# A change to a kernel

A Trainium2 kernel in Tile. Each change is traced through the code before it is run; then its result is given, and at the end why.

## The inputs

From the reference program:

~~~python
D_MODEL = 1024
BATCH = 1
SEQ = 1024
DEPTH = 2
GRID_W = 64
CTX_LEN = 256
EPS = 1e-6
POOL_WINDOWS = (2, 4, 8, 16)
POOL_GROUP = D_MODEL // 16
POOL_WIDTH = len(POOL_WINDOWS) * POOL_GROUP
DIFF_HEAD_DIM = 64
DIFF_V_DIM = 2 * DIFF_HEAD_DIM
DIFF_HEADS = (D_MODEL - POOL_WIDTH) // DIFF_V_DIM
DIFF_WIDTH = DIFF_HEADS * DIFF_V_DIM
QK_WIDTH = DIFF_HEADS * 2 * DIFF_HEAD_DIM
EVEN_IN_WIDTH = POOL_WIDTH + 2 * QK_WIDTH + DIFF_WIDTH
SPLIT_IDX = [POOL_WIDTH, POOL_WIDTH + QK_WIDTH, POOL_WIDTH + 2 * QK_WIDTH]
KV_START = POOL_WIDTH + QK_WIDTH
Q_BLOCK = 128
ROPE_THETA = 10000.0
ROPE_AXIS_PAIRS = DIFF_HEAD_DIM // 4
CHUNK = 128
SG_WIDTH = 2 * D_MODEL
SG_GROUPS = 8
SG_GROUP_DIM = SG_WIDTH // SG_GROUPS
FFN_HIDDEN = 4 * D_MODEL
kernel_name = 'hybrid_pool_diffattn_sgmlp_prefix_dit'
_first_inputs = setup_inputs
_narrow_inputs = setup_inputs
~~~

The reference program's inputs, by name, type and shape:

~~~text
x: float32 [1, 1024, 1024]
c: float32 [1, 1024]
ctx: float32 [1, 256, 1024]
c_ctx: float32 [1024]
ada_w: float32 [2, 1024, 6144]
ada_b: float32 [2, 6144]
norm_mix_g: float32 [2, 1024]
norm_ffn_g: float32 [2, 1024]
ffn_w1: float32 [2, 1024, 4096]
ffn_w2: float32 [2, 4096, 1024]
ev_w_in: float32 [1, 1024, 2560]
ev_w_out: float32 [1, 1024, 1024]
pool_w: float32 [1, 4, 64, 64]
pool_scale: float32 [1, 256]
q_norm_g: float32 [1, 64]
k_norm_g: float32 [1, 64]
lam_q1: float32 [1, 64]
lam_k1: float32 [1, 64]
lam_q2: float32 [1, 64]
lam_k2: float32 [1, 64]
sub_norm_g: float32 [1, 128]
od_w_in: float32 [1, 1024, 4096]
sg_ln_g: float32 [1, 2048]
sg_ln_b: float32 [1, 2048]
sg_w: float32 [1, 8, 128, 128]
sg_b: float32 [1, 8, 128]
od_w_out: float32 [1, 2048, 1024]
~~~

## The kernel

This version passes the check below. Parts that the changes do not touch are left out, as marked.

~~~python
from contextlib import ExitStack, contextmanager
import numpy as np
import concourse.bass as bass
import concourse.tile as tile
from concourse import mybir
from concourse.masks import make_identity
F32 = mybir.dt.float32
F32R = mybir.dt.float32r
AF = mybir.ActivationFunctionType
ALU = mybir.AluOpType
AX = mybir.AxisListType
PSUM = bass.MemoryType.PSUM
DRAM = bass.MemoryType.DRAM
P = 128
D = 1024
SEQ = 1024
CTX = 256
NK = SEQ + CTX
HEADS = 6
FF = 4096
EPS = 1e-6
LAM_INIT = 0.2
NT = SEQ // P
KT = D // P
POOL_WIDTH = 256
QK = 768
SGW = 2048
# ... lines 28 to 33 left out
class Net:
# ... lines 35 to 38 left out
        self.B = {}
        self.w1_pre = []
        E = mybir.EngineType
# ... lines 42 to 44 left out
    def group(self, fn):
        fn()
        ready = []
        for p in self.pend:
            p[0] -= 1
            if p[0] <= 0:
                ready.append(p)
        self.pend = [p for p in self.pend if p[0] > 0]
        for p in ready:
            p[1]()
    def later(self, fn, delay=1):
        self.pend.append([delay, fn])
# ... lines 57 to 59 left out
    def name(self, s):
        self.n += 1
        return f"{s}_{self.n}"
    def w_tile(self, shape):
        return self.wpool.tile(shape, F32R, tag="w", name=self.name("w"))
    def stage(self, shape):
        return self.spool.tile(shape, F32, tag="s", name=self.name("s"))
    def xt(self, shape, dt=F32):
        return self.xpool.tile(shape, dt, tag="x", name=self.name("x"))
    def ps(self, shape):
        return self.pspool.tile(shape, F32, tag="mm", bufs=self.n_mm, name=self.name("ps"))
    def tr(self, shape):
        return self.pspool.tile(shape, F32, tag="tr", bufs=self.n_tr, name=self.name("tr"))
    def bank(self, shape, tag):
        return self.bpool.tile(shape, F32, tag=tag, bufs=1, name=self.name(tag))
    def small(self, shape, tag, bufs=4):
        return self.smalls.tile(shape, F32, tag=tag, bufs=bufs, name=self.name(tag))
    def split(self, hi, lo, src):
        nc = self.nc
        nc.scalar.copy(out=hi, in_=src)
        nc.vector.tensor_sub(lo, src, hi.bitcast(F32))
# ... lines 81 to 87 left out
    def load_split(self, src, shape, scale=None, mk=None):
        nc = self.nc
        mk = mk or self.w_tile
        raw = self.stage(shape)
        nc.sync.dma_start(out=raw, in_=src)
        if scale is not None:
            nc.vector.tensor_mul(raw, raw, scale)
        hi, lo = mk(shape), mk(shape)
        self.split(hi, lo, raw)
        return hi, lo
    def mm3(self, ps, a, b, first, last, more=False):
        nc = self.nc
        (ah, al), (bh, bl) = a, b
        nc.tensor.matmul(ps, ah, bh, start=first, stop=False, skip_group_check=more)
        nc.tensor.matmul(ps, ah, bl, start=False, stop=False, skip_group_check=more)
        nc.tensor.matmul(ps, al, bh, start=False, stop=last, skip_group_check=more)
    def ada_row(self, l, part):
        return self.ad_d[l, 2 * part:2 * part + 2, :].rearrange("(o a) n -> o (a n)", o=1).broadcast_to([P, 1024])
    def row_tile(self, src=None):
# ... lines 107 to 124 left out
    def ada_end(self, l, g, hf, acc, delay=3, mk=None):
# ... lines 126 to 143 left out
    def ada_gen(self, l, g, hf, eng):
        c0 = g * 2048 + hf * 1024
        acc, ts = None, []
        for k in range(KT):
# ... lines 148 to 156 left out
            ts = []
# ... lines 158 to 160 left out
    def ada_late(self, l, items):
        todo = [(g, hf, k) for g, hf in items for k in range(KT)]
        ts = []
        def load(g, hf, k):
            c0 = g * 2048 + hf * 1024
            t = self.ada_tile([P, 1024])
            self.nc.gpsimd.dma_start(out=t, in_=self.i["ada_w"][l, k * P:(k + 1) * P, c0:c0 + 1024])
            self.last_ada = self.nc.cur_bb.bb.instructions[-1]
            ts.append(t)
# ... lines 170 to 183 left out
    def ada_big(self, l, g):
        ts = {}
        def load(hf, q):
            c0 = g * 2048 + hf * 1024
            t = ts[hf, q] = self.big(self.h0, [P, 2, 1024], F32)
            self.nc.gpsimd.dma_start(out=t, in_=self.i["ada_w"][l, q * 256:(q + 1) * 256, c0:c0 + 1024].rearrange("(k p) n -> p k n", p=P))
        def add(hf, q, acc):
            for k in range(2):
                self.ada_add(acc, ts[hf, q][:, k], 2 * q + k)
            if q == 3:
                self.ada_end(l, g, hf, acc, 1 if hf else 4)
# ... lines 195 to 215 left out
        return self.rpool.tile(shape, F32, tag="row", name=self.name("ad"))
    def rstd(self, ss, scale, n=1, tag="rstd"):
# ... lines 218 to 222 left out
    def norm_tile(self, X, t, a, b, H, delay=2):
        nc = self.nc
        xt, t0 = X[t], (t % 4) * P
        nc.scalar.dma_start(out=self.x_d[t], in_=xt)
        ss = self.small([P, 1], "ss")
        h = self.stage([P, 1024])
        nc.scalar.activation(h, xt, AF.Square, accum_out=ss)
        r = self.rstd(ss, 1.0 / D)
        if t < NT - 1:
            h = xt
        nc.vector.scalar_tensor_tensor(out=h, in0=xt, scalar=r, in1=a, op0=ALU.mult, op1=ALU.mult)
        def trans():
            for g in range(2):
                ps = self.tr([P, 4, P])
                for k in range(4):
                    nc.tensor.transpose(out=ps[:, k, :], in_=h[:, (g * 4 + k) * P:(g * 4 + k + 1) * P], identity=self.ident)
                dh = H[0][g][:, :, t0:t0 + P]
                dl = H[1][g][:, :, t0:t0 + P]
                for k in range(4):
                    nc.scalar.activation(dh[:, k], ps[:, k], AF.Identity, bias=b[:, g, k:k + 1])
                for k in range(4):
                    nc.vector.scalar_tensor_tensor(out=dl[:, k], in0=ps[:, k], scalar=b[:, g, k:k + 1], in1=dh[:, k].bitcast(F32),
                                                   op0=ALU.add, op1=ALU.subtract)
        self.later(trans, delay)
    def build(self):
        tc, nc = self.tc, self.nc
        with ExitStack() as es:
            self.es = es
            E = es.enter_context
# ... lines 252 to 265 left out
            self.hid_d = self.dram.tile([FF // 256, P, 2, SEQ], F32, name="hid_d")
            self.x_d = self.dram.tile([NT, P, D], F32, name="x_d")
# ... lines 268 to 278 left out
            self.pspool = E(tc.tile_pool(name="ps3", bufs=4, space=PSUM, reuse_waits="tile"))
            self.h0 = E(tc.tile_pool(name="h0", bufs=1, reuse_waits="tile"))
            H, X = self.phase3()
            H, X = self.ffn(0, H, self.next_l1)
            self.w1_pre = []
            H, X = self.layer1(H)
            self.ffn(1, H, None)
    def new_h(self, c):
        p = self.h0 if c == 0 else self.h1
        return tuple([self.big(p, [P, 4, 512]) for _ in range(2)] for _ in range(2))
    def big(self, pool, shape, dt=F32R):
        return pool.tile(shape, dt, tag="h", bufs=4, name=self.name("h"))
# ... lines 291 to 293 left out
    def phase01(self):
        tc, nc, I = self.tc, self.nc, self.i
# ... lines 296 to 306 left out
        ps = self.tr([P, 40])
# ... lines 308 to 316 left out
        with ExitStack() as es:
            hp = es.enter_context(tc.tile_pool(name="p1h", bufs=1))
            H = [(hp.tile([P, KT, 512], F32R, name=f"hh{c}"), hp.tile([P, KT, 512], F32R, name=f"hl{c}")) for c in range(2)]
            XT = {}
            def xhat(src, key, t, n):
# ... lines 322 to 328 left out
                def scale(r):
# ... lines 330 to 334 left out
                def trans(eng=1):
                    o = (t * P) % n
                    for g in range(2):
# ... lines 338 to 340 left out
                        for k2 in range(2):
                            kk = g * 2 + k2 if n == 512 else g
                            dst = XT[key][kk]
# ... lines 344 to 351 left out
            A = const.tile([P, 2, KT], F32, name="acol")
            B = const.tile([P, 2, KT], F32, name="bcol")
# ... lines 354 to 360 left out
            wx = er.enter_context(tc.tile_pool(name="p1w", bufs=5, reuse_waits="tile", side="right"))
            w0, heads = [], []
# ... lines 363 to 365 left out
            first = [self.ps([P, 384]) for _ in range(4)]
            with tc.tile_pool(name="ada0", bufs=3, reuse_waits="tile", side="right") as ap:
                ada, xs, rr, rope = {}, [], [], []
                sq = ap.tile([P, D], F32, tag="sq", bufs=1, name="sq")
                def load(k):
                    ada[k] = []
                    for part in range(2):
                        t = ap.tile([P, KT, P], F32, tag="ad", name=self.name("ad")) if part else self.ada_tile([P, KT, P])
                        c0 = part * D + k * P
                        nc.sync.dma_start(out=t, in_=I["ada_w"][0, :, c0:c0 + P].rearrange("(k p) e -> p k e", p=P))
                        ada[k].append(t)
                def cols(k):
# ... lines 378 to 383 left out
                    R = ap.tile([P, 2, P], F32, tag="R", bufs=2, name=self.name("R"))
                    nc.scalar.copy(out=R, in_=ps)
                    ada[k] = R
                def gains(k):
                    R = ada[k]
# ... lines 389 to 392 left out
                def prods(k, tiles=range(4)):
                    hi, lo = w0[k // 2]
# ... lines 395 to 409 left out
            wt = w0
            for h in range(HEADS):
# ... lines 412 to 414 left out
                if h < HEADS - 1:
# ... lines 416 to 419 left out
                    wt = self.head_weights(h + 1, wx, kks=range(1 if h == HEADS - 3 else 3))
# ... lines 421 to 436 left out
    def misc_consts(self):
        nc, I, const = self.nc, self.i, self.const
# ... lines 439 to 442 left out
        ps = self.tr([P, 11])
# ... lines 444 to 455 left out
    def rope_tables(self):
        nc, I = self.nc, self.i
# ... lines 458 to 488 left out
    def head_weights(self, h, wx, wt=None, kks=range(4)):
        nc = self.nc
        wt = [] if wt is None else wt
        in_wx = (range(5), (7,), range(4), (0, 7), range(5), ())[h]
        src = self.i["ev_w_in"][0][:, POOL_WIDTH:].rearrange("(k p) (s e) -> p k s e", p=P, s=3)
        sh = [P, 2, 3 * P]
        for kk in kks:
            raw = self.stage([P, 2, 3, P])
            for k2 in range(2):
                nc.sync.dma_start(out=raw[:, k2], in_=src[:, 2 * kk + k2, :, h * P:(h + 1) * P])
            hi, lo = (wx.tile(sh, F32R, tag="wx", name=self.name("wx")) if i in in_wx else self.w_tile(sh) for i in (2 * kk, 2 * kk + 1))
# ... lines 500 to 502 left out
    def in_head(self, h, H, HC, tp, wt, ad, first):
        nc = self.nc
        def tok(c, i, st):
            t = c * 4 + i
            done = first and c == 0
            ps = first[i] if done else self.ps([P, 384])
            def main():
                for k in range(0 if done else KT):
                    hi, lo = wt[k // 2]
                    self.mm3(ps, (H[c][0][:, k, i * P:(i + 1) * P], H[c][1][:, k, i * P:(i + 1) * P]),
                             (hi[:, k % 2, :], lo[:, k % 2, :]), k == 0, k == KT - 1)
# ... lines 514 to 540 left out
        def ctok(i, st):
            ps = self.ps([P, 256])
            def main():
                for k in range(KT):
                    hi, lo = wt[k // 2]
                    self.mm3(ps, (HC[0][:, k, i * P:(i + 1) * P], HC[1][:, k, i * P:(i + 1) * P]),
                             (hi[:, k % 2, P:], lo[:, k % 2, P:]), k == 0, k == KT - 1)
# ... lines 548 to 569 left out
    def spill_q(self, h, c0, ps):
        o = self.xt([P, 2, 512], F32R)
        self.split(o[:, 0, :], o[:, 1, :], ps.rearrange("p i t -> p (i t)"))
        for c in range(2):
            dst = self.qt_d[h, c, :, :, c0:c0 + 512].rearrange("a p t -> p a t")
# ... lines 575 to 581 left out
    def pool_branch(self, H, then):
        nc, I = self.nc, self.i
        W = I["ev_w_in"][0]
        wt = [self.load_split(W[kk * 512:(kk + 1) * 512, 0:POOL_WIDTH].rearrange("(k p) e -> p k e", p=P), [P, 4, 256])
              for kk in range(2)]
        self.merged_raw = {}
        raw = self.stage([P, 2, P])
# ... lines 589 to 595 left out
        PAD = 8
        L = SEQ + 2 * PAD
        mid = slice(PAD, PAD + SEQ)
        for ct in range(2):
# ... lines 600 to 603 left out
            for c in range(2):
                ps = self.ps([P, 512])
                def main():
                    for k in range(KT):
                        hi, lo = wt[k // 4]
                        self.mm3(ps, (hi[:, k % 4, ct * P:(ct + 1) * P], lo[:, k % 4, ct * P:(ct + 1) * P]),
                                 (H[c][0][:, k, :], H[c][1][:, k, :]), k == 0, k == KT - 1)
# ... lines 611 to 677 left out
    def attention(self, ha, hb):
# ... lines 679 to 681 left out
        for s in range(n + 7):
# ... lines 683 to 712 left out
            more = q >= 2 and p in pairs
# ... lines 714 to 736 left out
    def head_load(self, h, hp, hd):
        nc = self.nc
        qs = hp.tile([P, 2, SEQ], F32R, tag="q", name=self.name("q"))
        ks = hp.tile([P, 2, 2, NK], F32R, tag="k", name=self.name("k"))
        v = hp.tile([P, NK], F32, tag="v", name=self.name("v"))
        hd[h] = {"q": qs, "k": ks, "v": v, "o": self.xt([P, NT, P]),
                 "z0": self.small([P, NT], "z0", 2), "ms": self.small([P, NT], "ms", 2)}
        yield
        nc.gpsimd.dma_start(out=qs, in_=self.qt_d[h].rearrange("c a p t -> (a p) c t"))
        yield
        for c in range(2):
            nc.gpsimd.dma_start(out=ks[:, c], in_=self.kt_d[h, c].rearrange("d p a t -> (d p) a t"))
            yield
        nc.sync.dma_start(out=v, in_=self.v_d[h])
        yield
# ... lines 752 to 759 left out
    def s_max(self, st, c, i):
        s = (slice(0, 512), slice(512, NK))[i]
        self.nc.vector.tensor_reduce(st["nm"][c][:, i:i + 1], st["s"][c][:, s], axis=AX.X, op=ALU.max, negate=True)
# ... lines 763 to 771 left out
    def combine(self, st, fast):
# ... lines 773 to 778 left out
        if fast:
            nc.vector.scalar_tensor_tensor(out=e0, in0=e1, scalar=cc, in1=e0, op0=ALU.mult, op1=ALU.add)
# ... lines 781 to 783 left out
    def wT(self, st, pair, g, act, wide):
# ... lines 785 to 796 left out
        dst = pair["pt"][g][:, 0:n, o:o + P]
        if act:
            nc.scalar.copy(out=dst, in_=ps[:, 0:n, :])
        else:
            nc.vector.tensor_copy(out=dst, in_=ps[:, 0:n, :])
    def pv(self, pair, k0, k1, last=False):
        nc = self.nc
        if k0 == 0:
            pair["ps"] = self.pspool.tile([P, 256], F32, tag="pv", bufs=1, name=self.name("pv"))
        for k in range(k0, k1):
            nc.tensor.matmul(pair["ps"], pair["h"]["v"][:, k * P:(k + 1) * P], pair["pt"][k // 4][:, k % 4, :],
                             start=(k == 0), stop=(k == NK // P - 1))
        if k1 == NK // P:
            pair["oT"] = self.tp.tile([P, 256], F32, tag="qn", name=self.name("oT"))
            (nc.vector.tensor_copy if last else nc.scalar.copy)(out=pair["oT"], in_=pair["ps"])
    def pair_out(self, pair):
        nc, hd, pr, oT = self.nc, pair["h"], pair["pr"], pair["oT"]
        o, ms = hd["o"], hd["ms"]
        ps = self.tr([P, 2, P])
# ... lines 816 to 823 left out
        zz = self.small([P, NT], "zz", 2)
        r = self.small([P, NT], "rr", 2)
        V, A = nc.vector, nc.scalar
        self.tail += [
            lambda: V.tensor_mul(zz, hd["z0"], hd["z0"]),
            lambda: V.tensor_scalar(zz, zz, EPS, 1.0, op0=ALU.mult, op1=ALU.mult),
            lambda: V.scalar_tensor_tensor(out=ms, in0=ms, scalar=1.0 / P, in1=zz, op0=ALU.mult, op1=ALU.add),
            lambda: A.activation(r, ms, AF.Ln),
            lambda: A.activation(r, r, AF.Exp, scale=-0.5),
            lambda: V.tensor_mul(ms, ms, r),
            lambda: V.tensor_mul(ms, ms, r),
            lambda: V.tensor_scalar(ms, ms, -0.5, 1.5, op0=ALU.mult, op1=ALU.add),
            lambda: V.tensor_mul(ms, ms, r),
        ]
        for i in range(4):
            w = slice(i * 2, i * 2 + 2)
            self.tail.append(lambda w=w: V.tensor_mul(o[:, w], o[:, w], ms[:, w].unsqueeze(2).broadcast_to([P, 2, P])))
    def tail_op(self):
        if self.tail:
            self.tail.pop(0)()
    def phase3(self):
        tc, nc, I = self.tc, self.nc, self.i
        H, X, M = [None, None], [], []
        g1b = self.row_tile(self.ada_row(0, 2))
        ad = self.ada_big(1, 0)
        next(ad)
        with tc.tile_pool(name="mgl", bufs=4, reuse_waits="tile") as ml, tc.tile_pool(name="mgh", bufs=12, reuse_waits="tile") as mh:
            for k in range(KT):
                hi, lo = ((mh if k < 6 else ml).tile([P, SEQ], F32R, tag="m", name=self.name("m")) for _ in range(2))
                for c in range(2):
                    s = slice(c * 512, (c + 1) * 512)
                    if k < 2:
                        self.split(hi[:, s], lo[:, s], self.merged_raw[k][:, s])
# ... lines 857 to 861 left out
                    nc.scalar.activation(hi[:, s], ps, AF.Copy, scale=self.gsub)
                    nc.vector.scalar_tensor_tensor(out=lo[:, s], in0=ps, scalar=self.gsub, in1=hi[:, s].bitcast(F32),
                                                   op0=ALU.mult, op1=ALU.subtract)
                M.append((hi, lo))
            for t in range(NT):
                x = self.xt([P, D])
                nc.scalar.dma_start(out=x, in_=I["x"][0, t * P:(t + 1) * P, :])
                X.append(x)
            for n in range(2):
                s = slice(n * 512, (n + 1) * 512)
                wt = []
                for kk in range(4):
                    src = I["ev_w_out"][0, kk * 256:(kk + 1) * 256, s].rearrange("(k p) e -> p k e", p=P)
                    wt.append(self.load_split(src, [P, 2, 512], scale=g1b[:, s].unsqueeze(1).broadcast_to([P, 2, 512])))
                if n == 1:
                    for _ in ad:
                        pass
                    a, b = self.rows_mod(I["norm_ffn_g"][0:1, :], 0, 3, 4)
                    H[0] = self.new_h(0)
                for t in range(NT):
                    ps = self.ps([P, 512])
                    def main():
                        for k in range(KT):
                            hi, lo = wt[k // 2]
                            self.mm3(ps, (M[k][0][:, t * P:(t + 1) * P], M[k][1][:, t * P:(t + 1) * P]),
                                     (hi[:, k % 2, :], lo[:, k % 2, :]), k == 0, k == KT - 1)
                    self.group(main)
                    nc.vector.tensor_add(X[t][:, s], X[t][:, s], ps)
                    if n == 0:
                        next(ad, None)
                    if n == 1 and t < 4:
                        self.norm_tile(X, t, a, b, H[0])
                    if n == 1 and t == 4:
                        self.w1_pre = [self.w1_load(0, 0, 0)]
        self.h1 = self.es.enter_context(self.tc.tile_pool(name="h1", bufs=1, reuse_waits="tile"))
        H[1] = self.new_h(1)
        with self.pinned(self.pe_pool[1:]):
            first = self.sums_first(H)
            for t in range(4, NT):
                self.norm_tile(X, t, a, b, H[1], delay=(t - 2) // 2)
                if t > 4:
                    next(first)
                if t == 5:
# ... lines 905 to 920 stand in the diff
            for g in range(2):
                if (ch, g) in B:
                    continue
                B[ch, g] = self.rpool.tile([P, 2, 512], F32, tag="row", name=self.name("T")) if ch and g else self.xt([P, 2, 512])
                s = slice(2 * ch, 2 * ch + 2)
                self.nc.gpsimd.tensor_add(B[ch, g], H[0][0][g][:, s].bitcast(F32), H[0][1][g][:, s].bitcast(F32))
                yield
    def sums(self, H):
        nc = self.nc
        f32 = lambda t, s=slice(None): t[:, s].bitcast(F32)
        T1, T2 = ([self.tp.tile([P, 4, 512], F32R, tag="T", name=self.name("T")) for _ in range(2)] for _ in range(2))
        T3, T4 = [], []
        self.T = (T1, T2, T3, T4)
        G, V = nc.gpsimd, nc.vector
        row = lambda: self.rpool.tile([P, 2, 512], F32, tag="row", name=self.name("T"))
        S = [slice(0, 2), slice(2, 4)]
        for _ in self.sums_first(H):
            pass
        B = self.B
        yield
        for ch in range(2):
            s = S[ch]
            t, t3, t4 = row(), B[ch, 0], B[ch, 1]
            b12, b22 = ([f32(H[1][i][g], s) for i in range(2)] for g in range(2))
            V.tensor_sub(t, b12[0], t3)
            V.tensor_add(t, t, b12[1])
            self.split(T1[0][:, s], T1[1][:, s], t)
            V.tensor_sub(t, b22[0], t)
            V.tensor_add(t, t, b22[1])
            yield
            G.tensor_sub(t3, t, t3)
            G.tensor_sub(t4, t4, t)
            self.split(T2[0][:, s], T2[1][:, s], t)
            yield
            for T, src in ((T3, t3), (T4, t4)):
                T.append([self.xt([P, 2, 512], F32R) for _ in range(2)])
                self.split(T[ch][0], T[ch][1], src)
            yield
# ... lines 959 to 965 left out
    def ffn1(self, l, H):
        nc = self.nc
        ops = self.sums(H)
        next(ops)
        self.B = {}
        w1 = self.w1_pre
        for f in range(len(w1), 4):
            w1.append(self.w1_load(l, 0, f))
        NP = FF // 256
        W = self.i["ffn_w1"][l]
        prep = self.pair_prep(W, 2)
        for n, (c, f) in enumerate(((0, 0), (0, 1), (0, 2), (1, 0), (1, 1), (0, 3), (1, 2), (1, 3))):
            ps = self.ps([P, 512])
            def main():
                for k in range(KT):
                    self.mm3(ps, (w1[f][0][:, k, :], w1[f][1][:, k, :]), self.hk(H, c, k), k == 0, k == KT - 1)
            self.group(main)
            o = self.half()
            self.sq_relu(o, ps)
            nc.sync.dma_start(out=self.hid_d[f // 2, :, f % 2, c * 512:(c + 1) * 512], in_=o)
            if n > 1:
                next(prep, None)
                next(ops, None)
        for g in (prep, ops):
            for _ in g:
                pass
        self.run_pairs(W, 2, NP, H, FfnPair)
        self.flush()
    def run_pairs(self, W, first, n, H, cls):
        state = {}
        if first not in self.pw:
            for _ in self.pair_prep(W, first):
                pass
        new = cls(self, first)
        new.load(0)
        new.load(1)
        for i in range(first, n + 1):
            nxt = self.pair_prep(W, i + 1) if i + 1 < n else iter(())
            with self.pinned(self.pin_engines[1:2] if i < n - 4 else ()):
                new = self.pair(i, i < n, i > first, H, state, nxt, new, cls if i + 1 < n else None)
    def pair_prep(self, W, i):
        nc = self.nc
        w = self.pw[i] = {}
        ra, rb = self.stage([P, 4, 256]), self.stage([P, 4, 256])
        for g, raw in enumerate((ra, rb)):
            nc.sync.dma_start(out=raw, in_=W[g * 512:(g + 1) * 512, i * 256:(i + 1) * 256].rearrange("(k p) f -> p k f", p=P))
        a11, a21, a12, a22 = ra[:, :, 0:P], ra[:, :, P:2 * P], rb[:, :, 0:P], rb[:, :, P:2 * P]
        def put(nm, src):
            t = self.w_tile([P, 2, 4, P])
            self.split(t[:, 0], t[:, 1], src)
            w[nm] = t
        G = nc.gpsimd
        put("a11", a11)
        yield
        put("a12", a12)
        yield
        put("a22", a22)
        G.tensor_add(a22, a21, a22)
        yield
        put("s1", a22)
        G.tensor_sub(a21, a11, a21)
        G.tensor_sub(a11, a22, a11)
        yield
        put("s2", a11)
        yield
        G.tensor_sub(a12, a12, a11)
        put("s3", a21)
        yield
        put("s4", a12)
        yield
    def product(self, ps, w, bk, first):
        def main():
            for k in range(4):
                self.mm3(ps, (w[:, 0, k, :], w[:, 1, k, :]), bk(k), first and k == 0, k == 3, not first)
        self.group(main)
    def pair(self, i, cur, old, H, state, nxt, n, cls):
        nc = self.nc
        V = nc.vector
# ... lines 1044 to 1048 left out
        o = state.pop("o", None)
        new = None
        if cur:
            n.A, n.w = self.ps([P, 512]), w
            state["o"] = n
            self.product(n.A, w["a11"], bk(0, 0), True)
            p1 = self.half()
            nc.scalar.copy(out=p1, in_=n.A)
            next(nxt, None)
        if old:
            self.product(o.A, o.w["a22"], tx(T4), False)
            o.act(1, 0, o.A, True)
        if cur:
            B = self.tr([P, 512])
            self.product(B, w["a12"], bk(0, 1), True)
            V.tensor_add(p1, p1, B)
            if old:
                n.mix(0, 0)
                n.act(0, 0, p1)
            next(nxt, None)
        if old:
            self.product(o.C, o.w["s4"], bk(1, 1), False)
            V.tensor_add(o.u, o.u, o.C)
            o.act(0, 1, o.u)
        if cur:
            self.product(n.A, w["s2"], tk(T2), False)
            n.u = self.half()
            nc.scalar.copy(out=n.u, in_=n.A)
            if not old:
                n.mix(0, 0)
                n.act(0, 0, p1)
            n.mix(1, 0)
            next(nxt, None)
            if cls:
                new = cls(self, i + 1)
                new.load(0)
            n.C = self.ps([P, 512])
            self.product(n.C, w["s1"], tk(T1), True)
            n.mix(1, 1)
            next(nxt, None)
            self.product(n.A, w["s3"], tx(T3), False)
            v = self.half()
            nc.scalar.copy(out=v, in_=n.A)
            V.tensor_add(v, v, n.C)
            n.act(1, 1, v)
            n.mix(0, 1)
            if new:
                new.load(1)
# ... lines 1097 to 1125 stand in the diff
            for t in ts:
# ... lines 1127 to 1141 stand in the diff
            for f in after:
                f()
            yield
        def sub(o, x, y, eng=G):
# ... lines 1146 to 1174 stand in the diff
            for k in range(4):
# ... lines 1176 to 1192 stand in the diff
                    bank[t] = self.ps([P, 512])
                self.block_mm(bank[t], op, t, not cont)
                if q is None:
                    if b == 0 and p == 0:
# ... lines 1197 to 1292 stand in the diff
        self.pw = {}
        with ExitStack() as es:
            op = lambda name, bufs=1: es.enter_context(tc.tile_pool(name=name, bufs=bufs, reuse_waits="tile"))
            self.tp = op("tt", 4)
            self.hp5 = op("t5", 5)
            with self.pinned(self.pe_pool):
                self.ffn1(l, H)
        with tc.tile_pool(name="hid", bufs=8, reuse_waits="tile") as hp, self.pinned(self.pe_pool):
            es = ExitStack()
            def usum(done=False):
                if done:
                    return es.close()
                up = es.enter_context(tc.tile_pool(name="us", bufs=4, reuse_waits="tile", side="right"))
                return [up.tile([P, 512], F32, tag="u", name=self.name("u")) for _ in range(4)]
            return self.ffn2(self.i["ffn_w2"][l], self.ada_row(l, 5), hp, nxt, self.pre_v, usum)
    def w1_load(self, l, j, f):
        c0 = j * 512 + f * P
        return self.load_split(self.i["ffn_w1"][l, :, c0:c0 + P].rearrange("(k p) f -> p k f", p=P), [P, KT, P])
    def next_l1(self):
        return self.rows_mod(self.i["norm_mix_g"][1:2, :], 1, 0, 1)
    def pre_v(self):
        self.es_wx = ExitStack()
# ... lines 1315 to 1321 stand in the diff
        return self.rows_mod(self.i["norm_ffn_g"][1:2, :], 1, 3, 4)
    def proj_weight(self, W, c0, kk, mk=None):
        return self.load_split(W[kk * 256:(kk + 1) * 256, c0:c0 + 512].rearrange("(k p) e -> p k e", p=P), [P, 2, 512], mk=mk)
    def proj(self, H, wt, t):
        c, o = t // 4, (t % 4) * P
        ps = self.ps([P, 512])
        def main():
            for k in range(KT):
                hi, lo = wt[k // 2]
                hh, hl = self.hk(H, c, k)
                self.mm3(ps, (hh[:, o:o + P], hl[:, o:o + P]), (hi[:, k % 2, :], lo[:, k % 2, :]), k == 0, k == KT - 1)
        self.group(main)
        return ps
    def layer1(self, H):
        tc, nc, I = self.tc, self.nc, self.i
        W = I["od_w_in"][0]
        mv, rs = self.mv, self.lnr
        self.pw = {}
        with ExitStack() as es, self.pinned(self.pe_pool):
            op = lambda name, bufs=1: es.enter_context(tc.tile_pool(name=name, bufs=bufs, reuse_waits="tile"))
            self.hp5 = op("t5", 5)
            bs = op("l1v").tile([P, NT, 4, 6], F32, name="bs")
            es_t = ExitStack()
            for j in range(4):
                if j == 1:
                    self.es_wx.close()
                    self.tp = es_t.enter_context(tc.tile_pool(name="tt", bufs=4, reuse_waits="tile"))
                    self.B = {}
                    ops = self.sums(H)
                wt = self.wv + [self.proj_weight(W, SGW + j * 512, kk) for kk in range(len(self.wv), 4)]
                self.wv = []
                for t in range(NT):
                    ps = self.proj(H, wt, t)
                    v = self.half()
                    nc.scalar.activation(v, ps, AF.Gelu)
                    nc.vector.bn_stats(out=bs[:, t, j, :], in_=v)
                    nc.scalar.dma_start(out=self.vv_d[t, j], in_=v)
                    if j == 1:
                        next(ops, None)
                    if j == 1 and t == 4:
                        for _ in ops:
                            pass
                        ad = self.ada_late(1, ((1, 0), (1, 1), (2, 0), (2, 1)))
                    for _ in range(2 if (j, t) > (1, 4) else 0):
                        next(ad, None)
                    if (j, t) == (3, 5):
                        for _ in ad:
                            pass
# ... lines 1370 to 1375 left out
            self.run_pairs(W, 0, SGW // 256, H, SgPair)
            es_t.close()
            return self.ffn2(I["od_w_out"][0], self.ada_row(1, 2), op("hid", 8), self.next_f1, self.pre_f1,
                             lambda done=False: None if done else [self.half() for _ in range(4)], True)
    def gate_consts(self):
        nc, I = self.nc, self.i
        ct = self.big(self.h1, [P, 2048], F32)
# ... lines 1383 to 1387 left out
        self.ubuf = self.big(self.h1, [P, 2, 2, 512], F32)
        nc.gpsimd.memset(self.ones, 1.0)
        raw = self.stage([P, 8, P])
        nc.sync.dma_start(out=raw, in_=I["sg_w"][0].rearrange("g m n -> m g n"))
        gb = self.stage([P, P])[0:32]
        for i, nm in enumerate(("sg_ln_g", "sg_ln_b")):
            nc.sync.dma_start(out=gb[16 * i:16 * i + 16], in_=I[nm].rearrange("o (f p) -> (o f) p", p=P))
        def trans():
            for h in range(2):
                ps = self.tr([P, 4, P])
                for g in range(4):
                    nc.tensor.transpose(out=ps[:, g, :], in_=raw[:, h * 4 + g, :], identity=self.ident)
# ... lines 1400 to 1403 left out
        self.later(trans, 2)
class FfnPair:
    def __init__(self, net, i):
        self.net, self.i = net, i
        self.hid = net.big(net.h1, [P, 2, SEQ], F32)
    def mix(self, q, c):
        pass
    def load(self, c):
        pass
    def act(self, q, c, src, psum=False):
        net, nc = self.net, self.net.nc
        out = self.hid[:, q, c * 512:(c + 1) * 512]
# ... lines 1416 to 1419 left out
        if (q, c) == (0, 1):
            nc.sync.dma_start(out=net.hid_d[self.i], in_=self.hid)
class SgPair:
# ... lines 1423 to 1429 left out
    def load(self, c):
        net, nc, i = self.net, self.net.nc, self.i
        v = self.v[c] = net.rpool.tile([P, 4, 256], F32, tag="row", name=net.name("v"))
        n0 = len(nc.cur_bb.bb.instructions)
        nc.sync.dma_start(out=v, in_=net.vv_d[c * 4:c * 4 + 4, i // 2, :, (i % 2) * 256:(i % 2) * 256 + 256].rearrange("t p e -> p t e"))
        net.order(nc.cur_bb.bb.instructions[n0:], net.last_ada)
        for b in range(4):
            t = c * 4 + b
            nc.scalar.activation(v[:, b], v[:, b], AF.Identity, scale=net.lnr[:, t:t + 1], bias=net.mv[:, t, 0:1])
    def bias(self):
        net, nc, i = self.net, self.net.nc, self.i
        ps = net.tr([P, 2, P])
# ... lines 1442 to 1447 left out
    def mix(self, q, c):
# ... lines 1449 to 1452 left out
        ps = net.tr([P, 4, P])
# ... lines 1454 to 1456 left out
        nc.vector.scalar_tensor_tensor(out=out, in0=ps, scalar=net.gcols[:, 0, f:f + 1],
                                       in1=self.bt[:, q].unsqueeze(1).broadcast_to([P, 4, P]), op0=ALU.mult, op1=ALU.add)
    def act(self, q, c, src, psum=False):
# ... lines 1460 to 1464 left out
        nc.sync.dma_start(out=net.hid_d[self.i, :, q, c * 512:(c + 1) * 512], in_=out)
# ... lines 1466 to 1470 left out
def shape_tables():
# ... lines 1472 to 1477 left out
    tile_it = lambda m: np.ascontiguousarray(m.reshape(NT, P, 64).transpose(1, 0, 2)).astype(np.float32)
    pinv = np.zeros((2, P, SEQ), np.float32)
    for g, w in enumerate((2, 4, 8, 16)):
        lo, hi = np.clip(t - w // 2, 0, SEQ), np.clip(t + w // 2, 0, SEQ)
        pinv[g // 2, (g % 2) * 64:(g % 2) * 64 + 64] = (1.0 / (hi - lo)).astype(np.float32)
    return {"rope_a": tile_it(a), "rope_b": tile_it(b), "pool_inv": pinv}
def kernel(**inputs):
    import concourse.bacc as bacc
    from concourse.bass_utils import run_bass_kernel_spmd
# ... lines 1487 to 1490 left out
    for name, a in host.items():
        arrays[f"in_{name}_dram"] = a
        aps[name] = nc.dram_tensor(f"in_{name}_dram", a.shape, mybir.dt.from_np(a.dtype), kind="ExternalInput").ap()
# ... lines 1494 to 1498 left out
~~~

## The check

Each version is built for the chip and then run in the instruction-level simulator with its race detector on. The run must end, and the outputs must be finite and agree with the reference within bounds. A version can fail by a data race, a semaphore race, a deadlock, NaN or inf, wrong values, a read of memory that it has not written, or a refusal by the build. The simulator fills memory that was never written with NaN and refuses most reads of bytes that still belong to an earlier tile. Tile gives a tile its slot at its first write; tiles of one tag take their slots in the order in which the code first writes them, while other ready work may be reordered; a deadlock over slots is found when the kernel is built.

## Change 1, to the kernel above

~~~diff
--- before.py
+++ after.py
@@ -905,16 +905,6 @@
                     self.w1_pre.append(self.w1_load(0, 0, 1))
         self.X = X
         return H, X
-    def out_accum(self, X, S, wt, t, ks):
-        nc = self.nc
-        for n in range(2):
-            s = slice(n * 512, (n + 1) * 512)
-            ps = self.ps([P, 512])
-            def main():
-                for k in range(ks):
-                    self.mm3(ps, S(k), (wt[k][0][:, s], wt[k][1][:, s]), k == 0, k == ks - 1)
-            self.group(main)
-            nc.vector.tensor_add(X[t][:, s], X[t][:, s], ps)
     def sums_first(self, H):
         B = self.B
         for ch in range(2):
@@ -1097,29 +1087,24 @@
             for _ in nxt:
                 pass
         return new
-    def w2_tiles(self, c):
-        hh = [x for g in zip(*self.new_h(c)) for x in g]
-        halves = [x[:, g:g + 2] for x in hh for g in (0, 2)]
-        return lambda shape: halves.pop(0).rearrange("p a n -> p (a n)")
-    def block_prep(self, W, g2b, hp, n):
+    def block_prep(self, W, g2b, hp, n, load_x):
         nc = self.nc
         G = nc.gpsimd
         raw, ahead = {}, {}
-        def load(role, f0):
+        def load(role, f0, pool=None):
             i, j = int(role[1]) - 1, int(role[2]) - 1
-            t = self.big(self.h1 if role in ("b11", "a11", "b21", "a12") else self.h0, [P, 4, 512], F32)
+            t = self.big(pool or self.h0 if pool or role in ("b11", "a11", "b21", "a12") else self.h1, [P, 4, 512], F32)
             if role[0] == "a":
                 q = f0 // 256 + 2 * j
                 for g in range(2):
-                    nc.sync.dma_start(out=t[:, 2 * g:2 * g + 2], in_=self.hid_d[q + g, :, :, i * 512:(i + 1) * 512])
+                    nc.sync.dma_start(out=t[:, 2 * g:2 * g + 2], in_=self.hid_d[q + g, :, :, (1 - i) * 512:(2 - i) * 512])
             else:
                 s = slice(j * 512, (j + 1) * 512)
                 nc.sync.dma_start(out=t, in_=W[f0 + i * 512:f0 + (i + 1) * 512, s].rearrange("(k p) n -> p k n", p=P))
                 nc.vector.tensor_mul(t, t, g2b[:, s].unsqueeze(1).broadcast_to([P, 4, 512]))
             ahead[role] = t
-        def put_b(op, src, g, mk=None):
-            sh = [P, 2, 512]
-            hi, lo = (mk or self.w_tile)(sh), (mk or self.w_tile)(sh)
+        def put_b(op, src, g):
+            hi, lo = self.w_tile([P, 2, 512]), self.w_tile([P, 2, 512])
             self.split_ps(hi, lo, src[:, 2 * g:2 * g + 2], lambda h, l, x: [(h[:, i:i + 1], l[:, i:i + 1], x[:, i:i + 1]) for i in range(2)])
             op[1].append((hi, lo))
         def put_a(op, src, ts):
@@ -1127,15 +1112,17 @@
                 z = hp.tile([P, 2, 4, P], F32R, tag="hid", name=self.name("hid"))
                 self.split_ps(z[:, 0], z[:, 1], src[:, :, t * P:(t + 1) * P], lambda h, l, x: [(h, l, x)])
                 op[0].append(z)
-        def put(a, b, before=(), after=(), mk=None):
-            op = ([], [])
+        def put(a, b, before=(), after=(), w=None):
+            op = ([], w or [])
             self.ops.append(op)
-            put_b(op, raw[b], 0, mk)
-            yield
-            put_b(op, raw[b], 1, mk)
+            if not w:
+                put_b(op, raw[b], 0)
+                yield
+                put_b(op, raw[b], 1)
             for f in before:
                 f()
-            yield
+            if not w:
+                yield
             put_a(op, raw[a], (0, 1))
             yield
             put_a(op, raw[a], (2, 3))
@@ -1146,29 +1133,39 @@
             return lambda: eng.tensor_sub(raw[o], raw[x], raw[y])
         def add(o, x, y, eng=G):
             return lambda: eng.tensor_add(raw[o], raw[x], raw[y])
-        for role in ("b11", "a11", "b21", "a12", "b22", "b12", "a21", "a22"):
-            load(role, 512)
+        w0 = [self.load_split(W[g * 256:(g + 1) * 256, 0:512].rearrange("(k p) n -> p k n", p=P), [P, 2, 512],
+                              scale=g2b[:, 0:512].unsqueeze(1).broadcast_to([P, 2, 512])) for g in range(2)]
+        for k, role in enumerate(("a11", "b21", "a12", "b11", "b22", "b12", "a21", "a22")):
+            if k in (4, 7):
+                load_x(range(4, NT) if k == 4 else range(0, 4))
+            load(role, 0)
         for b in range(n):
             raw.update(ahead)
-            f0 = 512 + (b + 1) * 1024
-            more = b + 1 < n
-            nx = lambda *roles: [lambda r=r: load(r, f0) for r in roles] if more else []
-            mk = None
+            f0 = (b + 1) * 1024
+            nx = lambda *roles: [lambda r=r: load(r, f0) for r in roles]
             E = G if b else nc.vector
-            yield from put("a11", "b11", [sub("b12", "b22", "b12", E)], [sub("a11", "a11", "a21", E)])
-            yield from put("a12", "b21", [add("b11", "b11", "b12"), sub("b21", "b21", "b11")])
-            yield from put("a11", "b12", [sub("b12", "b22", "b11")], [add("a21", "a21", "a22")])
-            yield from put("a22", "b21", nx("b11"), [sub("a22", "a22", "a11")] + nx("a11"))
-            yield from put("a22", "b11", nx("b21"), [sub("a12", "a12", "a22")] + nx("b22"))
-            yield from put("a21", "b12", nx("b12"), nx("a21"))
-            if not more:
-                halves = []
-                def mk(shape):
-                    if not halves:
-                        z = self.big(self.h1, [P, 4, 512])
-                        halves.extend((z[:, 0:2], z[:, 2:4]))
-                    return halves.pop(0)
-            yield from put("a12", "b22", nx("a22"), nx("a12"), mk=mk)
+            first = [sub("b12", "b22", "b12", E)], [sub("a11", "a11", "a21", E)], None if b else w0
+            cross = [add("b11", "b11", "b12"), sub("b21", "b21", "b11")]
+            third = [sub("b12", "b22", "b11")], [add("a21", "a21", "a22")]
+            yield from put("a11", "b11", *first)
+            if b + 1 < n:
+                yield from put("a12", "b21", cross)
+                yield from put("a11", "b12", *third)
+                yield from put("a22", "b21", nx("b11"), [sub("a22", "a22", "a11")] + nx("a11"))
+                yield from put("a22", "b11", nx("b21"), [sub("a12", "a12", "a22")] + nx("b22"))
+                yield from put("a21", "b12", nx("b12"), nx("a21"))
+                yield from put("a12", "b22", nx("a22"), nx("a12"))
+            else:
+                def again():
+                    load("a12", f0 - 1024, self.h1)
+                    load("b21", f0 - 1024, self.h1)
+                    raw["A12"], raw["B21"] = ahead["a12"], ahead["b21"]
+                yield from put("a11", "b12", cross + third[0], third[1])
+                yield from put("a22", "b21", [], [sub("a22", "a22", "a11")])
+                yield from put("a22", "b11", [], [sub("a12", "a12", "a22")])
+                yield from put("a21", "b12", [], [again])
+                yield from put("a12", "b22")
+                yield from put("A12", "B21")
     def block_mm(self, ps, op, t, first):
         a, b = op
         def main():
@@ -1176,17 +1173,16 @@
                 self.mm3(ps, (a[t][:, 0, k, :], a[t][:, 1, k, :]), (b[k // 2][0][:, k % 2, :], b[k // 2][1][:, k % 2, :]),
                          first and k == 0, k == 3, not first)
         self.group(main)
-    def block(self, X, U, b, n, step):
-        nc = self.nc
-        V, G = nc.vector, nc.gpsimd
-        L, R = slice(0, 512), slice(512, 1024)
+    def block(self, X, U, b, n, step, done):
+        nc = self.nc
+        V = nc.vector
         bank = [None] * 4
-        quarter = lambda i, j, t: X[4 * i + t][:, (L, R)[j]]
-        todo = []
-        if b == n - 1:
-            todo = [(q, t) for q in ((0, 1), (1, 0), (1, 1)) for t in range(4)]
-        for p, dst in enumerate(((None, 0), ((0, 0), 1), ((1, 1), 0), ((1, 0), 1), (None, 0), ((1, 1), 0), ((0, 1), 1))):
-            q, cont = dst
+        plan = ((None, 0), ((0, 0), 1), ((1, 1), 0), ((1, 0), 1), (None, 0), ((1, 1), 0), ((0, 1), 1))
+        last = b == n - 1
+        for p in (0, 2, 3, 4, 5, 6, 1) if last else range(7):
+            q, cont = plan[p]
+            if last and p == 1:
+                cont = 0
             op = self.ops.pop(0)
             for t in range(4):
                 if not cont:
@@ -1197,96 +1193,72 @@
                         nc.scalar.copy(out=U[t], in_=bank[t])
                     else:
                         V.tensor_add(U[t], U[t], bank[t])
-                else:
-                    V.tensor_add(quarter(*q, t), quarter(*q, t), bank[t])
+                if q is not None or last and p == 0:
+                    z = self.quarter(X, *(q or (0, 0)), t)
+                    V.tensor_add(z, z, bank[t])
+                if last:
+                    done(p, t)
                 step()
-                if p > 4:
-                    for _ in range(2):
-                        if todo:
-                            z, i = todo.pop(0)
-                            G.tensor_add(quarter(*z, i), quarter(*z, i), U[i])
+    @staticmethod
+    def quarter(X, i, j, t):
+        return X[4 * (1 - i) + t][:, j * 512:(j + 1) * 512]
     def ffn2(self, W, gate, hp, nxt, pre, usum, early=False):
-        nc, I = self.nc, self.i
-        NJ = W.shape[0] // 512
-        X = []
+        nc = self.nc
+        V, G = nc.vector, nc.gpsimd
+        X = [None] * NT
         g2b = self.row_tile(gate)
-        for t in range(NT):
-            x = self.xt([P, D])
-            nc.scalar.dma_start(out=x, in_=self.x_d[t])
-            X.append(x)
+        def load_x(ts):
+            for t in ts:
+                X[t] = self.xt([P, D])
+                nc.sync.dma_start(out=X[t], in_=self.x_d[t])
         self.X = X
         NH = [None, None]
-        hid, w2 = {}, []
-        def load_hid(j, c, g):
-            raw = self.stage([P, 2, 512])
-            nc.sync.dma_start(out=raw, in_=self.hid_d[j * 2 + g, :, :, c * 512:(c + 1) * 512])
-            hi, lo = (hp.tile([P, 2, 512], F32R, tag="hid", name=self.name("hid")) for _ in range(2))
-            self.split(hi, lo, raw)
-            hid[c, g] = hi, lo
-        def load_w2(j, k, mk=None):
-            w2.append(self.load_split(W[j * 512 + k * P:j * 512 + (k + 1) * P, :], [P, D], scale=g2b, mk=mk))
-        def accum(t):
-            c, o = t // 4, (t % 4) * P
-            self.out_accum(X, lambda k: tuple(z[:, k % 2, o:o + P] for z in hid[c, k // 2]), w2, t, 4)
-        mk = self.w2_tiles(0)
-        for k in range(4):
-            load_w2(0, k, mk)
-            if k > 1:
-                load_hid(0, 0, k % 2)
-        for g in range(2):
-            load_hid(0, 1, g)
-        n = (NJ - 2) // 2
+        rows = {}
+        n = W.shape[0] // 1024
         self.ops = []
-        prep = self.block_prep(W, g2b, hp, n)
-        for t in range(NT):
-            accum(t)
-            if t > 3:
-                next(prep)
-        hid, w2 = {}, []
-        def final():
-            for k in range(4):
-                load_w2(NJ - 1, k)
-                if k < 2:
-                    load_hid(NJ - 1, 0, k)
-                yield
-            for g in range(2):
-                load_hid(NJ - 1, 1, g)
-                yield
-        fin = final()
-        def step():
-            try:
-                next(prep)
-            except StopIteration:
-                next(fin, None)
+        prep = self.block_prep(W, g2b, hp, n, load_x)
+        for _ in range(4):
+            next(prep)
+        step = lambda: next(prep, None)
+        def store(t, j):
+            s = slice(j * 512, (j + 1) * 512)
+            nc.sync.dma_start(out=self.out[0, t * P:(t + 1) * P, s], in_=X[t][:, s])
+        def norm(t):
+            c = t // 4
+            if t % 4 == 0:
+                NH[c] = self.new_h(c)
+                if c:
+                    self.B = {}
+                    rows["sums"] = self.sums_first(NH)
+            self.norm_tile(X, t, *rows["ab"], NH[c], delay=3 if t == NT - 1 else 4)
+            if c and early:
+                next(rows["sums"])
+        def done(p, t):
+            if p == 3 and t == 0 and nxt:
+                rows["ab"] = nxt()
+            if p == 4:
+                z = self.quarter(X, 1, 0, t)
+                G.tensor_add(z, z, U[t])
+                if not nxt:
+                    store(t, 0)
+            if p == 5:
+                z = self.quarter(X, 1, 1, t)
+                V.tensor_add(z, z, U[t])
+                z = self.quarter(X, 0, 1, t)
+                G.tensor_add(z, z, U[t])
+                norm(t) if nxt else store(t, 1)
+            if p == 6:
+                if t == 0:
+                    usum(True)
+                    if nxt:
+                        pre()
+                if not nxt:
+                    store(4 + t, 1)
+            if p == 1:
+                norm(4 + t) if nxt else store(4 + t, 0)
         U = usum()
         for b in range(n):
-            self.block(X, U, b, n, step)
-        for g in (fin,):
-            for _ in g:
-                pass
-        usum(True)
-        if nxt:
-            a, b = nxt()
-            pre()
-            first = self.sums_first(NH)
-            self.B = {}
-        for t in range(NT):
-            c = t // 4
-            accum(t)
-            if nxt:
-                if t % 4 == 0:
-                    NH[c] = self.new_h(c)
-                norm = lambda t=t, c=c: self.norm_tile(X, t, a, b, NH[c], delay=min(4, 9 - t))
-                if t == NT - 1:
-                    self.later(norm)
-                else:
-                    norm()
-                if t > 5 and early:
-                    next(first)
-            else:
-                for n in range(2):
-                    s = slice(n * 512, (n + 1) * 512)
-                    nc.sync.dma_start(out=self.out[0, t * P:(t + 1) * P, s], in_=X[t][:, s])
+            self.block(X, U, b, n, step, done)
         return NH, X
     def ffn(self, l, H, nxt):
         tc = self.tc
@@ -1315,7 +1287,7 @@
         wx = self.es_wx.enter_context(self.tc.tile_pool(name="wx", bufs=2, reuse_waits="tile", side="right"))
         W = self.i["od_w_in"][0]
         mk = lambda s: wx.tile(s, F32R, tag="wx", name=self.name("wx"))
-        self.wv = [self.proj_weight(W, SGW, 0), self.proj_weight(W, SGW, 1, mk)]
+        self.wv = [self.proj_weight(W, SGW, kk, mk if kk == 1 else None) for kk in range(4)]
     def pre_f1(self):
         self.w1_pre = [self.w1_load(1, 0, 0)]
     def next_f1(self):
~~~

### Trace

1. The diff, hunk by hunk.
- `out_accum` and `w2_tiles` go; the direct products on the first and last 512 rows of W go with them.
- `load` swaps h0 and h1 (tag "h", 4 slots each), takes a `pool`, and flips the token half to `(1 - i) * 512`.
- `put_b` loses `mk`; `put` takes ready weights `w`.
- `block_prep` makes `w0` (stage, "w"), calls `load_x`, starts at row 0, and reorders the last block with `again`.
- `block` runs the last block as 0,2,3,4,5,6,1 and calls `done`; the bank tag is "mm".
- `ffn2` loads X on `nc.sync` and moves `nxt`, `pre`, `usum(True)`, norm and the stores into `done`.
- `pre_v` prepares four weight pairs instead of two.

2. Does the block still cover all of K? `n = W.shape[0] // 1024` is 4 for the FFN and 2 for od_w_out. Loads start at `load(role, 0)` and go on at `f0 = (b + 1) * 1024`. For a roles `q = f0 // 256 + 2 * j`, so j=1 lies 512 features further, matching `f0 + i * 512` in the b roles. The last block ends at 4096 or 2048, so rows formerly done directly are covered once.

3. Token flip. a1x holds tokens 512–1023, and `quarter` returns `X[4 * (1 - i) + t]`, so i=0 is X[4..7]. The two flips agree.

4. Algebra of a normal block. p0 is a11·b11, then b12 becomes b22−b12 and a11 becomes a11−a21. p1 is a12·b21, then b11 becomes T2=b11+b22−b12 and b21 becomes b21−T2. p2 is S3·T3 with S3=a11−a21 and T3=b22−b12; b12 then becomes b12−b11 and a21 becomes S1=a21+a22. p3 is a22·(b21−T2), p4 is S2·T2 with S2=S1−a11, p5 is S1·T1 with T1=b12−b11, p6 is (a12−S2)·b22. U collects p0 and p4. This is Winograd's form: quarter (0,0) is p0+p1, and the others each get U.

5. Last block. Second comes `put("a11", "b12", cross + third[0], third[1])`: both b12 halves are taken first, then b11, b21 and b12 change in that order, the same values as before. a12 is overwritten after p4, so p1 needs the originals. `again` loads them with `f0 - 1024`, which equals b·1024, and stores them as A12 and B21 before `put("A12", "B21")`. Ops are appended in the order 0,2,3,4,5,6,1, matching `block`. With `cont = 0` p1 opens a fresh bank, and p0's bank is added to (0,0) by `last and p == 0`. Values close.

6. `w0`. Is it b11? `W[g * 256:(g + 1) * 256, 0:512]` with the same g2b scale is b11's k slices 2g and 2g+1. `None if b else w0` limits it to block 0, and raw b11 is also loaded for T2.

7. Lead of `prep`. The first put has two yields, so four `next` calls finish p0 and p1's weights. At p0 the steps t=0,1 write p1's four a tiles and t=2,3 write p2's weights. Every p therefore starts with its op complete and the next op's weights made; the same holds across a block boundary. "hid" needs 4+4 of its 8 slots.

8. Slots of h0 and h1. h0 holds a11, b21, a12, b11. At p3 the new b11 takes the slot of b21, just read by `put_b`; new a11 follows the last read of a11; new b21 follows p4's `put_b` of b11; new a12 follows p6's `put_a`. h1: new b22 follows the last read of a22, new b12 that of b12, a21 that of a21, a22 that of b22. In the last block `again` needs two h1 slots after p5's put, and a22, b12 and a21 are all dead by then. No slot waits on a later reader.

9. Can the new H tiles clash? H[0] is first written by trans(0): norm(0) is queued at p5 t=0 with delay 4, so it runs after the group of p6 t=0. The last h0 reader is a12 in p6's `put_a`, written at p5 t=0,1. H[1] is first written after p1, while A12's readers are written at p6 t=0,1 and B21's at p5 t=2,3. Both close.

10. Is each X tile final when used? X[t] left half: p3's add, then U at p4. Right half: p2, p5, then U in `done(5, t)`, followed by norm(t). X[4+t] right: U at p5, p6's bank at p6. Left: p0 and p1. norm(4+t) is at p1, after p6. In the last FFN the stores at p4, p5, p6 and p1 cover all sixteen halves, each after its last add. U has p4 before its first use.

11. In `ffn`, U's pool closes at `done(6, 0)`. The last read of U is `done(5, 3)`, earlier in the code. The "wx" pool opens after the close on the same side, in stack order.

12. Pending transposes. trans(4..6) have delay 4 from p1 t=0..2 and run after groups 1, 2, 3 of the next phase; trans(7), with delay 3, after group 3. `proj` first reads H[1] at its fifth group. In `ffn1` the order begins (0,0),(0,1),(0,2),(1,0), so H[1] is first read by the fourth, and `next(ops)` at n=2 follows group three. Closed with nothing to spare.

13. `sums_first` early: first stepped at p1 t=0, reading H[0]. trans(3) runs after p6 t=3's group, before that. `self.B = {}` is set before the generator first runs. Its four steps take three x slots and one row; X[0..3] are already dead there.

14. Does `pre` make a cycle over "w"? At p6 t=0, p6 and p1 own four tiles each; `pre_v` asks for six more. In a tight pool the last pair waits for p1's matmuls. Those need p6's remaining adds and p1's a tiles, none of which reads the wv tiles, so the data graph has no cycle; ready work may pass the waiting splits. The "w" count stands in left-out lines. `nxt` at p3 holds rows beside g2b, whose last read in `again` does not depend on rows_mod; the row count is left out too.

15. PSUM. Non-last blocks keep four banks as before. In the last block p0's and p1's banks are separate, so fewer are held through. G only touches SBUF (U, X), as the Trainium skill's PSUM page demands for GpSimd, and each V add has at most one PSUM input.

16. DRAM: x_d is read by `load_x`, then rewritten in `norm_tile`; both go through the DRAM tile, which orders them, and the X data itself depends on the load. Issuing on sync changes no ordering need. The sync loads of a11 and its neighbours wait only for work coded earlier.

17. Weighing: no wrong value, early read or slot cycle was found. The riskiest new access is the second use of a12 and b21 under A12 and B21, closed by `again` reloading them into dead h1 slots before the last put. The remaining risk is unseen pool counts and the larger share of Winograd rounding. The forecast is a pass.

Verdict before the run: it passes the check (chance of passing: 80 in 100).

### Result

The version passed the check. It also gave the right result on a Trainium2 chip.

## Why change 1 passed

A near version read memory that it had not written, or went out of bounds:

~~~text
RuntimeError: Attempt to read data for sbuf tensor h_3157_17396 (id: 2116) accessed memory that's potentially conflicting with
  - h_2971_16422 (line 290, 
~~~

From that version to this one:

~~~diff
--- before.py
+++ after.py
@@ -1231,5 +1231,5 @@
                     self.B = {}
                     rows["sums"] = self.sums_first(NH)
-            self.norm_tile(X, t, *rows["ab"], NH[c], delay=4)
+            self.norm_tile(X, t, *rows["ab"], NH[c], delay=3 if t == NT - 1 else 4)
             if c and early:
                 next(rows["sums"])
~~~

The tightest place is the last transpose of `H[1]`. `norm(7)` is called after the group of p1, t=3. `group` runs `fn()` before it counts `p[0] -= 1`, so a delay of 4 issues `trans` only after the fourth group of the next phase, and a delay of 3 after the third.

`ffn1` runs (0,0), (0,1), (0,2), (1,0). After its third group, at n=2, `next(ops, None)` makes `sums` read all 512 columns of `H[1]` in `V.tensor_sub(t, b12[0], t3)`. The fourth group reads `H[1]` through `self.hk(H, c, k)`. With `delay=3 if t == NT - 1 else 4`, the `trans` of tile 7 is traced before both, so Tile sees the write first.

The near version had 4 for every tile. Its reads of the last 128 columns were traced before their writes. The message fits: an "h" tile, `h_3157`, read where `h_2971` still lay. The message names neither the reader nor the phase; likely it is the `tensor_sub` after layer 1, since `proj` reads `H[1]` only from its fifth group. The rule is that a dependency follows trace order. The old code protected this with `delay=min(4, 9 - t)` and a deferred `norm` for the last tile.

The trace in hindsight. Step 12 decided it: it counted `trans` of tile 7 to the third group and found no slack. One claim there is false: "H[1] is first read by the fourth". The first read traced is `V.tensor_sub(t, b12[0], t3)` in `sums`, reached by `next(ops, None)` at n=2, before the fourth group. Delay 3 still precedes it. The step did not say that this call reads `H[1]`. Step 14 rested on left-out "w" and row counts; the build and the run settle that no slot deadlock arises, and the passing check settles the doubt over rounding for this input. Step 17 ranked the A12 and B21 reload as riskiest; the near run points to the delay instead.

To carry over. When a delayed callback writes a tile, count the groups from its queueing to the first traced reader in each following phase, vector reads between groups included. Check whether the counter falls before or after the group's own matmuls.
